# Second-layer input projections: high and low activation halves merged into one wide matmul, with eviction shared by the Scalar and Vector engines

A Trainium2 kernel in raw Bass, reviewed for correctness before it was run.

## The reference

~~~python
import jax, jax.numpy as jnp
from jax import lax
import numpy as np
D_MODEL = 1024
BATCH = 1
SEQ = 256
DEPTH = 2
RET_HEADS = 8
RET_DK = 64
RET_DV = D_MODEL // RET_HEADS
RET_CHUNK = 128
RET_ROPE_BASE = 10000.0
ATT_HD = 64
ATT_HEADS = D_MODEL // ATT_HD
ATT_KV_HEADS = 4
WINDOW = 128
ATT_BLOCK = 128
ROPE_DIMS = ATT_HD // 4
ROPE_THETA = 500000.0
PEER_HEADS = 8
PEER_NKEYS = 128
PEER_EXPERTS = PEER_NKEYS * PEER_NKEYS
PEER_QDIM = 256
PEER_TOPK = 16
PEER_CHUNK = 128
EPS = 1e-6
NEG_INF = -1e30
kernel_name = "hybrid_retention_swa_peer_adaln"
def rmsnorm(x, g):
    xf = x.astype(jnp.float32)
    y = xf * lax.rsqrt(jnp.mean(xf * xf, axis=-1, keepdims=True) + EPS)
    return (y * g.astype(jnp.float32)).astype(x.dtype)
def rotary(t, positions, n_rot, base):
    half = n_rot // 2
    inv = jnp.power(base, -jnp.arange(half, dtype=jnp.float32) * (2.0 / n_rot))
    ang = positions.astype(jnp.float32)[..., None] * inv
    cos = jnp.cos(ang)[:, :, None, :].astype(t.dtype)
    sin = jnp.sin(ang)[:, :, None, :].astype(t.dtype)
    t1 = t[..., :half]
    t2 = t[..., half:n_rot]
    rot = jnp.concatenate([t1 * cos - t2 * sin, t2 * cos + t1 * sin], axis=-1)
    if n_rot == t.shape[-1]:
        return rot
    return jnp.concatenate([rot, t[..., n_rot:]], axis=-1)
def retention(q, k, v):
    B, S, H, dk = q.shape
    dv = v.shape[-1]
    C = RET_CHUNK
    N = S // C
    dt = q.dtype
    k = k * (dk ** -0.5)
    qc = q.reshape(B, N, C, H, dk)
    kc = k.reshape(B, N, C, H, dk)
    vc = v.reshape(B, N, C, H, dv)
    log_g = jnp.log(1.0 - jnp.power(2.0, -5.0 - jnp.arange(H, dtype=jnp.float32)))
    idx = jnp.arange(C, dtype=jnp.float32)
    diff = idx[:, None] - idx[None, :]
    decay = jnp.where(diff >= 0, jnp.exp(log_g[:, None, None] * jnp.maximum(diff, 0.0)), 0.0)
    scores = jnp.einsum('bnchd,bnmhd->bnhcm', qc, kc) * decay.astype(dt)
    inner = jnp.einsum('bnhcm,bnmhe->bnche', scores, vc)
    k_w = jnp.exp(log_g[:, None] * (C - 1.0 - idx)[None, :]).astype(dt)
    kv = jnp.einsum('bnmhd,bnmhe,hm->nbhde', kc, vc, k_w)
    chunk_decay = jnp.exp(log_g * C).astype(kv.dtype)[:, None, None]
    def step(state, kv_i):
        return state * chunk_decay + kv_i, state
    _, prev = lax.scan(step, jnp.zeros((B, H, dk, dv), kv.dtype), kv)
    q_w = jnp.exp(log_g[:, None] * (idx + 1.0)[None, :]).astype(dt)
    cross = jnp.einsum('bnchd,nbhde,hc->bnche', qc, prev, q_w)
    return (inner + cross).reshape(B, S, H, dv)
def head_groupnorm(o, g):
    B, S, H, dv = o.shape
    of = o.astype(jnp.float32)
    mu = jnp.mean(of, axis=-1, keepdims=True)
    var = jnp.mean(jnp.square(of - mu), axis=-1, keepdims=True)
    y = ((of - mu) * lax.rsqrt(var + EPS)).reshape(B, S, H * dv)
    return (y * g.astype(jnp.float32)).astype(o.dtype)
def sliding_window_attention(q, k, v, sinks):
    B, S, HQ, Dh = q.shape
    HKV = k.shape[2]
    G = HQ // HKV
    L = ATT_BLOCK
    N = S // L
    qb = (q * (Dh ** -0.5)).reshape(B, N, L, HKV, G, Dh)
    kb = k.reshape(B, N, L, HKV, Dh)
    vb = v.reshape(B, N, L, HKV, Dh)
    def with_prev(t):
        prev = jnp.concatenate([jnp.zeros_like(t[:, :1]), t[:, :-1]], axis=1)
        return jnp.concatenate([prev, t], axis=2)
    kk = with_prev(kb)
    vv = with_prev(vb)
    s = jnp.einsum('bnqhgd,bnkhd->bnhgqk', qb, kk).astype(jnp.float32)
    qi = jnp.arange(L)[:, None]
    ki = jnp.arange(2 * L)[None, :]
    rel = qi + L - ki
    kpos = jnp.arange(N)[:, None, None] * L - L + ki[None]
    valid = (rel >= 0)[None] & (rel < WINDOW)[None] & (kpos >= 0)
    s = jnp.where(valid[None, :, None, None], s, NEG_INF)
    sink = sinks.astype(jnp.float32).reshape(1, 1, HKV, G, 1, 1)
    m = jnp.maximum(jnp.max(s, axis=-1, keepdims=True), sink)
    p = jnp.exp(s - m)
    p = p / (jnp.sum(p, axis=-1, keepdims=True) + jnp.exp(sink - m))
    o = jnp.einsum('bnhgqk,bnkhd->bnqhgd', p.astype(v.dtype), vv)
    return o.reshape(B, S, HQ * Dh)
def token_mixer(h, positions, w_in, ret_gn_g, sinks, w_out):
    B, S, _ = h.shape
    widths = (RET_HEADS * RET_DK, RET_HEADS * RET_DK, RET_HEADS * RET_DV, RET_HEADS * RET_DV,
              ATT_HEADS * ATT_HD, ATT_KV_HEADS * ATT_HD, ATT_KV_HEADS * ATT_HD, D_MODEL, D_MODEL)
    cuts = [int(c) for c in np.cumsum(widths)[:-1]]
    proj = h @ w_in
    rq, rk, rv, rg, aq, ak, av, gate_a, gate_b = jnp.split(proj, cuts, axis=-1)
    rq = rotary(rq.reshape(B, S, RET_HEADS, RET_DK), positions, RET_DK, RET_ROPE_BASE)
    rk = rotary(rk.reshape(B, S, RET_HEADS, RET_DK), positions, RET_DK, RET_ROPE_BASE)
    ro = retention(rq, rk, rv.reshape(B, S, RET_HEADS, RET_DV))
    ya = head_groupnorm(ro, ret_gn_g) * jax.nn.silu(rg)
    aq = rotary(aq.reshape(B, S, ATT_HEADS, ATT_HD), positions, ROPE_DIMS, ROPE_THETA)
    ak = rotary(ak.reshape(B, S, ATT_KV_HEADS, ATT_HD), positions, ROPE_DIMS, ROPE_THETA)
    yb = sliding_window_attention(aq, ak, av.reshape(B, S, ATT_KV_HEADS, ATT_HD), sinks)
    merged = jax.nn.sigmoid(gate_a) * ya + jax.nn.sigmoid(gate_b) * yb
    return merged @ w_out
def peer(h, wq, k1, k2, u, v):
    B, S, D = h.shape
    H, K, half = PEER_HEADS, PEER_TOPK, PEER_QDIM // 2
    q = (h @ wq).reshape(B, S, H, PEER_QDIM)
    s1 = jnp.einsum('bshd,hnd->bshn', q[..., :half], k1).astype(jnp.float32)
    s2 = jnp.einsum('bshd,hnd->bshn', q[..., half:], k2).astype(jnp.float32)
    v1, i1 = lax.top_k(s1, K)
    v2, i2 = lax.top_k(s2, K)
    cand = (v1[..., :, None] + v2[..., None, :]).reshape(B, S, H, K * K)
    cand_idx = (i1[..., :, None] * PEER_NKEYS + i2[..., None, :]).reshape(B, S, H, K * K)
    top_s, pos = lax.top_k(cand, K)
    experts = jnp.take_along_axis(cand_idx, pos, axis=-1)
    gates = jax.nn.softmax(top_s, axis=-1).astype(h.dtype)
    n_chunk = (B * S) // PEER_CHUNK
    hx = h.reshape(n_chunk, PEER_CHUNK, D)
    ex = experts.reshape(n_chunk, PEER_CHUNK, H * K)
    gx = gates.reshape(n_chunk, PEER_CHUNK, H * K)
    def one_chunk(args):
        xc, ec, gc = args
        act = jax.nn.gelu(jnp.einsum('td,tkd->tk', xc, u[ec]), approximate=False)
        return jnp.einsum('tk,tkd->td', act * gc, v[ec])
    y = lax.map(one_chunk, (hx, ex, gx))
    return y.reshape(B, S, D)
def setup_inputs(seed: int = 0) -> dict:
    key = jax.random.key(seed)
    ks = jax.random.split(key, 18)
    D = D_MODEL
    in_w = 2 * RET_HEADS * RET_DK + 2 * RET_HEADS * RET_DV + ATT_HEADS * ATT_HD + 2 * ATT_KV_HEADS * ATT_HD + 2 * D
    nrm = jax.random.normal
    x = nrm(ks[0], (BATCH, SEQ, D), jnp.float32)
    c = nrm(ks[1], (BATCH, D), jnp.float32)
    positions = (jnp.arange(SEQ, dtype=jnp.int32)[None, :]
                 + jax.random.randint(ks[2], (BATCH, 1), 0, 1024, dtype=jnp.int32))
    ada_w = nrm(ks[3], (DEPTH, D, 6 * D), jnp.float32) * (0.2 * D ** -0.5)
    ada_b = nrm(ks[4], (DEPTH, 6 * D), jnp.float32) * 0.1
    norm1_g = 1.0 + 0.05 * nrm(ks[5], (DEPTH, D), jnp.float32)
    norm2_g = 1.0 + 0.05 * nrm(ks[6], (DEPTH, D), jnp.float32)
    w_in = nrm(ks[7], (DEPTH, D, in_w), jnp.float32) * D ** -0.5
    ret_gn_g = 1.0 + 0.05 * nrm(ks[8], (DEPTH, RET_HEADS * RET_DV), jnp.float32)
    sinks = 0.5 * nrm(ks[9], (DEPTH, ATT_HEADS), jnp.float32)
    w_out = nrm(ks[10], (DEPTH, D, D), jnp.float32) * D ** -0.5
    peer_wq = nrm(ks[11], (DEPTH, D, PEER_HEADS * PEER_QDIM), jnp.float32) * D ** -0.5
    peer_k1 = nrm(ks[12], (DEPTH, PEER_HEADS, PEER_NKEYS, PEER_QDIM // 2), jnp.float32) * (PEER_QDIM // 2) ** -0.5
    peer_k2 = nrm(ks[13], (DEPTH, PEER_HEADS, PEER_NKEYS, PEER_QDIM // 2), jnp.float32) * (PEER_QDIM // 2) ** -0.5
    peer_u = nrm(ks[14], (DEPTH, PEER_EXPERTS, D), jnp.float32) * D ** -0.5
    peer_v = nrm(ks[15], (DEPTH, PEER_EXPERTS, D), jnp.float32) * PEER_HEADS ** -0.5
    final_g = 1.0 + 0.05 * nrm(ks[16], (D,), jnp.float32)
    return {"x": x, "c": c, "positions": positions, "ada_w": ada_w, "ada_b": ada_b,
            "norm1_g": norm1_g, "norm2_g": norm2_g, "w_in": w_in, "ret_gn_g": ret_gn_g,
            "sinks": sinks, "w_out": w_out, "peer_wq": peer_wq, "peer_k1": peer_k1,
            "peer_k2": peer_k2, "peer_u": peer_u, "peer_v": peer_v, "final_g": final_g}
def reference(x, c, positions, ada_w, ada_b, norm1_g, norm2_g, w_in, ret_gn_g, sinks, w_out,
              peer_wq, peer_k1, peer_k2, peer_u, peer_v, final_g):
    cond = jax.nn.silu(c)
    for l in range(DEPTH):
        mod = cond @ ada_w[l] + ada_b[l]
        sh1, sc1, g1, sh2, sc2, g2 = jnp.split(mod, 6, axis=-1)
        h = rmsnorm(x, norm1_g[l]) * (1.0 + sc1[:, None]) + sh1[:, None]
        x = x + g1[:, None] * token_mixer(h, positions, w_in[l], ret_gn_g[l], sinks[l], w_out[l])
        h = rmsnorm(x, norm2_g[l]) * (1.0 + sc2[:, None]) + sh2[:, None]
        x = x + g2[:, None] * peer(h, peer_wq[l], peer_k1[l], peer_k2[l], peer_u[l], peer_v[l])
    return rmsnorm(x, final_g)
_drawn_inputs = setup_inputs
def setup_inputs(seed=0):
    import zlib
    import numpy as np
    out = dict(_drawn_inputs(seed))
    spreads = {}
    factors = {'norm1_g': 5.647, 'norm2_g': 5.557, 'ret_gn_g': 8.0, 'sinks': 32.762}
    for name, (base, spread) in spreads.items():
        noise = np.random.default_rng([zlib.crc32(name.encode()), seed]).standard_normal(out[name].shape)
        drawn = base * np.exp(spread * noise) if base else spread * noise
        out[name] = __import__('jax').numpy.asarray(drawn.astype(out[name].dtype))
    for name, factor in factors.items():
        out[name] = (out[name] * factor).astype(out[name].dtype)
    return out
~~~

## The kernel before

This version passed the check below.

Parts that the change does not touch are left out, as marked.

~~~python
from contextlib import ExitStack
import concourse.bass as bass
import concourse.mybir as mybir
import numpy as np
F32 = mybir.dt.float32
F32R = mybir.dt.float32r
F16 = mybir.dt.float16
I32 = mybir.dt.int32
U32 = mybir.dt.uint32
ALU = mybir.AluOpType
ACT = mybir.ActivationFunctionType
AX_X = mybir.AxisListType.X
ds = bass.ds
P = 128
D = 1024
SEQ = 256
DEPTH = 2
EPS = 1e-6
KC = D // P
TB = SEQ // P
RH, RDK, RDV = 8, 64, 128
AH, AKV, AHD = 16, 4, 64
ATT_SCALE = AHD ** -0.5
RSTD_FACTOR = -0.5 / D
LOW_AT = 4
PH, NKEYS, TOPK = 8, 128, 16
UNITS = TB * PH
REMOVED = -3.0e38
C_RQ, C_RK, C_RV, C_AQ, C_AK, C_AV, C_GB, C_GA, C_RG = 0, 4, 8, 16, 24, 26, 28, 36, 44
V_HALF = 512
N_WIN = 52
N_ROT = 9
GA_RAW = 41
N_WOUT, N_WQ, N_U, N_V = KC, 2 * PH, NKEYS, NKEYS
B_WIN = 0
B_WOUT = B_WIN + N_WIN
B_WQ = B_WOUT + N_WOUT
B_U = B_WQ + N_WQ
B_V = B_U + N_U
N_TOKEN = C_AQ - C_RV + C_GB - C_AV
E_WIN = N_WIN - N_TOKEN
E_WQ, E_U, E_ALL = E_WIN, E_WIN + N_WQ, E_WIN + N_WQ + N_U
N_BLOCKS = B_V + N_V
RING = 4
LONG = 16
N_MOD = 6 * KC
SH1, SC1, G1, SH2, SC2, G2 = range(0, N_MOD, KC)
MOD_FIRST = 2 * KC
MOD_GROUP = 4
MOD_V = G2
MOD_AT = (5, 7, 9, 11, 12, 13, 14, 16, 18, 19, 21, 23, 25, 27, 42, 43, 47, 49, 51, 52, 53, 54, 55, 56)
PE_GROUP = 2
MOD_WIN = MOD_V - MOD_FIRST
assert len(MOD_AT) == MOD_WIN
V_COPIES = 5
SWAPS = 4
BATCH = 8
N_GATE = SEQ // BATCH
POOL_TOK, ACT_TOK = 3, 4
GATE_SCALE = 1024.0
W_PJ = 0
W_DS = W_PJ + N_WIN * SEQ
DW = SEQ + P
W_PT0 = W_DS
W_HF = W_DS + RH * DW
W_SQ = W_HF + KC * SEQ
W_JUNK = W_SQ
W_ROT = W_SQ + 1024
W_DECAY = W_SQ + KC * SEQ
W_S0 = W_DECAY
W_PT1 = W_DECAY
W_TRIG = W_DECAY + RH * DW
W_MASK = W_TRIG + 4 * SEQ
W_VTOK = W_MASK + 2 * P
VW = D + AKV * AHD
W_S1 = W_VTOK + TB * VW
assert W_PT1 + AH * 2 * P == W_MASK and W_S1 + AH * 2 * P <= NKEYS * SEQ
W_QT = 0
W_KT = W_DECAY
W_SCORE = 28672
UNIT_BLOCKS = 5
Q_FIRST = 7
N_EARLY = N_WQ - Q_FIRST
N_U1 = UNIT_BLOCKS * UNITS - N_EARLY
TURN_AT = N_U1 + 2
G_FIRST = N_U1 + 5
FILL_AT = (N_U1 - 3, N_U1 - 2, N_U1 + 1, N_U1 + 2, N_U1 + 3)
M_PROD = N_U1 + 6
N_PROD = N_U - M_PROD
def evicted(m):
    if m >= B_WQ:
        return E_WQ + m - B_WQ
    return m - (C_AQ - C_RV) * (m >= C_AQ) - (C_GB - C_AV) * (m >= C_GB)
def score_heads(j):
    h = 8 * (j // 4) + 4 * (j % 2) + 2 * (j // 2 % 2)
    return h, h + 1
def unit_at(i):
    pair, half, one = i // 4, i // 2 % 2, i % 2
    return PH * half + 2 * pair + one, 2 * pair + half
def gate_after(b):
    return G_FIRST + b * 50 // N_GATE
K_ID, K_ONE, K_IOTA = 0, 128, 256
K_FR, K_FA, K_EPS = 384, 385, 386
K_ALL = 388
V_N1, V_N2, V_GN, V_FIN = 0, 16, 32, 48
V_ADAB = 56
V_SINK = V_ADAB + DEPTH * N_MOD
V_C = V_SINK + DEPTH * AH
V_ALL = V_C + KC
# ... lines 110 to 112 left out
MAGIC = 12582912.0
PI_SAFE = 3.1415925
# ... lines 115 to 128 left out
        self.done(ins)
        self.wait()
    def loop(self, count, per, body, first=0):
        start = self.n
        with self.eng.Fori(first, count) as i:
            self.shift = (i - first) * per if per else 0
            body(i)
            assert self.n - start == per, (self.n - start, per)
        self.n, self.shift = start + (count - first) * per, 0
def build(nc, x, c, positions, consts, decay, mask, vectors, ada, win, wout, wq, keys, u, v, out):
    ctx = ExitStack()
    with ctx:
        def sb(name, shape, dt=F32):
            return ctx.enter_context(nc.sbuf_tensor(name, shape, dt))
        def sem(name):
            return ctx.enter_context(nc.semaphore(name))
        big = sb("big", [P, NKEYS * SEQ])
        xT = sb("xT", [P, KC, SEQ])
        h_hi = sb("h_hi", [P, KC, SEQ], F32R)
        h_lo = sb("h_lo", [P, KC, SEQ], F32R)
        raw = sb("raw", [P, RING, D])
        w_hi = sb("w_hi", [P, 2, D], F32R)
        w_lo = sb("w_lo", [P, 2, D], F32R)
        p_hi = sb("p_hi", [P, 2, SEQ], F32R)
        p_lo = sb("p_lo", [P, 2, SEQ], F32R)
        cond = sb("cond", [P, D])
        hot1 = sb("hot1", [P, 2, BATCH, NKEYS])
        hot2 = sb("hot2", [P, 2, BATCH, NKEYS])
        mod_ring1 = hot2[:].rearrange("p s b n -> p s (b n)")
        con = sb("con", [P, K_ALL])
        vec = sb("vec", [P, V_ALL])
        mod = sb("mod", [P, DEPTH, N_MOD])
        alpha = sb("alpha", [P, KC])
        rt = sb("rt", [P, 3, SEQ])
        mod_sum = sb("mod_sum", [P, 2 * MOD_GROUP])
        small = sb("small", [P, 2, 4, AH])
        moment = sb("moment", [P, 4, TB * RH])
        acted = sb("acted", [P, 2, SEQ])
# ... lines 167 to 170 left out
        ps = ctx.enter_context(nc.psum_tensor("ps", [P, 8, 512], F32))
        trig_dram = nc.dram_tensor("trig_scratch", [P, 4 * SEQ], F32, kind="Internal").ap()
        ident, ones, iota = (con[:, a:a + P] for a in (K_ID, K_ONE, K_IOTA))
        eps = con[:, K_EPS:K_EPS + 1]
        def words(at, *shape):
            n = int(np.prod(shape))
            ap = big[:, at:at + n]
# ... lines 178 to 209 left out
        tw = words(W_HF, 8, SEQ)
        sig = words(W_S1, D)
        turned_at = words(W_S1 + D, 2, SEQ)
        raw_in = [sem(f"raw_in{s}") for s in range(RING)]
        hi_ready, lo_ready, block_done, out_taken = map(sem, ("hi_ready", "lo_ready", "block_done", "out_taken"))
        small_in, vec_in, x_in, c_in, pos_in = map(sem, ("small_in", "vec_in", "x_in", "c_in", "pos_in"))
        act_step, vec_step, unit_step = map(sem, ("act_step", "vec_step", "unit_step"))
        sig_c, cond_ready, angles, trig_made, trig_out, trig_in = map(sem, (
            "sig_c", "cond_ready", "angles", "trig_made", "trig_out", "trig_in"))
        mod_in0 = [sem(f"mod_in0{s}") for s in range(MOD_FIRST)]
        scale_in = [sem(f"scale_in{g}") for g in range(MOD_FIRST // MOD_GROUP)]
        scale_made, cond_t_ready = sem("scale_made"), sem("cond_t_ready")
        mod_in1 = [sem(f"mod_in1{s}") for s in range(2)]
        mod_used = sem("mod_used")
        tables_in = sem("tables_in")
        keys_in = sem("keys_in")
        x_ready, sq_ready, ssq_ready, root_ready, scaled_x, hhi_ready, h_ready = map(sem, (
            "x_ready", "sq_ready", "ssq_ready", "root_ready", "scaled_x", "hhi_ready", "h_ready"))
        swap_in = [sem(f"swap_in{s}") for s in range(2)]
        sin_done, rotated, v_copied = map(sem, ("sin_done", "rotated", "v_copied"))
        ret_scored, ret_decayed, ret_out, ret_copied = map(sem, ("ret_scored", "ret_decayed", "ret_out", "ret_copied"))
        gn_shift = sem("gn_shift")
        gn_mean, gn_sq, gn_std, gn_normed, gn_turned, gn_scaled, gates_in = map(sem, (
            "gn_mean", "gn_sq", "gn_std", "gn_normed", "gn_turned", "gn_scaled", "gates_in"))
        att_taken, mix_done = map(sem, ("att_taken", "mix_done"))
        att_scored, att_max, att_exp, att_prob, att_turned, att_copied, att_out = map(sem, (
            "att_scored", "att_max", "att_exp", "att_prob", "att_turned", "att_copied", "att_out"))
        att_masked = sem("att_masked")
        merged, mhi_ready, mlo_ready = map(sem, ("merged", "mhi_ready", "mlo_ready"))
        score_ready, score_copied = map(sem, ("score_ready", "score_copied"))
        shifted, exped, gates_ready, choice_turned, choices_ready = map(sem, (
            "shifted", "exped", "gates_ready", "choice_turned", "choices_ready"))
        hot1_ready, hot2_pool, hot2_act, hot2_dve, gate_mat, gate_used = map(sem, (
            "hot1_ready", "hot2_pool", "hot2_act", "hot2_dve", "gate_mat", "gate_used"))
        ones_ready, score_used, producted = map(sem, ("ones_ready", "score_used", "producted"))
        phi_ready, plo_ready = map(sem, ("phi_ready", "plo_ready"))
        y_done, y_copied, y_turned = map(sem, ("y_done", "y_copied", "y_turned"))
        result, stored = map(sem, ("result", "stored"))
        EV = E_ALL
        bank = lambda b: ps[:, b, :]
        E, M, Y = (0, 1), (2, 3), (4, 5, 6, 7)
        block = ctx.enter_context(nc.Block())
        @block.sync
        def _(sp):
# ... lines 254 to 261 left out
            def swap(l, g):
                c, half = (2 * g, RDK // 2) if g < 4 else (C_AQ + 2 * (g - 4), AHD // 8)
                ge(sp, rotated, N_ROT * l + g - 1)
                sp.wait_ge(out_taken, l * EV + evicted(c + 1) + 1)
                for at in (0, half, RDK, RDK + half):
                    to = at + half if at % RDK == 0 else at - half
                    sp.dma_start(rot_tmp[to:to + half, g % 2], pj[at:at + half, c:c + 2, :]).then_inc(swap_in[g % 2], 16)
            def mods_first(g, which):
                for a in range(2):
# ... lines 271 to 297 left out
            for l in range(DEPTH):
                base = l * N_BLOCKS
                for q, (count, src) in enumerate(srcs):
# ... lines 301 to 305 left out
                    if q == 0:
                        if l:
                            for j in range(RING):
                                load(src, 0, j, base, l)
                            sp.wait_ge(block_done, l * N_BLOCKS)
                            sp.wait_ge(trig_out, 16)
                            sp.dma_start(words(W_TRIG, 4 * SEQ), trig_dram).then_inc(trig_in, 16)
# ... lines 313 to 329 left out
                    if q == 4 and l + 1 < DEPTH:
                        def both(i):
                            for j in range(RING):
                                load(src, i, j, base, l)
# ... lines 334 to 357 left out
        def _(pool):
            for l in range(DEPTH):
                pool.wait_ge(choices_ready, 2 * (l + 1))
                pool.wait_ge(gates_ready, l + 1)
                def hot(i, first=False):
                    for s in range(2):
                        b = 2 * i + s
# ... lines 365 to 374 left out
        def _(act):
            st = Steps(act, act_step)
            def round_hi(n, j):
                act.wait_ge(raw_in[j], (n - j) * (16 // RING) + 16)
                ge(act, block_done, n - 1)
                nc.scalar.copy(w_hi[:, j % 2, :], raw[:, j, :]).then_inc(hi_ready, 1)
            def take(n, dst, func, j):
                act.wait_ge(block_done, n + 1)
                nc.scalar.activation(dst, bank(E[j % 2])[:, 0:SEQ], func).then_inc(out_taken, 1)
            act.wait_ge(c_in, 16)
            nc.scalar.activation(sig, cond[:], ACT.Sigmoid).then_inc(sig_c, 1)
# ... lines 386 to 417 left out
            for l in range(DEPTH):
                norm(2 * l, SH1, l * N_BLOCKS)
                def copy_v(f):
                    act.wait_ge(block_done, l * N_BLOCKS + C_RV + 4 * (f + 1))
                    for t in range(TB):
                        nc.scalar.copy(vtok[:, t, V_HALF * f:V_HALF * (f + 1)], bank((E, M)[f][t])).then_inc(v_copied, 1)
                def copy_av():
                    act.wait_ge(block_done, l * N_BLOCKS + C_GB)
                    nc.scalar.copy(vtok[:, :, D:VW], bank(M[1]).rearrange("p (t n) -> p t n", t=TB)).then_inc(v_copied, 1)
                def copy_ret(g):
                    act.wait_ge(ret_out, 4 * l + g + 1)
# ... lines 429 to 463 left out
                    last.then_inc(att_exp, 1)
                def copy_p(b, g):
                    act.wait_ge(att_turned, 12 * l + 4 * b + g + 1)
                    if b == 0:
                        o = p_t[0][:, 4 * g:4 * g + 4, 0, :]
                        i_ = bank(M[g % 2]).rearrange("p (h n) -> p h n", h=4)
                    else:
                        o = p_t[1][:, 2 * g:2 * g + 2, :, :]
                        i_ = bank(M[g % 2]).rearrange("p (h k n) -> p h k n", h=2, k=2)
                    nc.scalar.copy(o, i_).then_inc(att_copied, 1)
                def merged_hi(g):
                    act.wait_ge(merged, 4 * l + g + 1)
                    o = h_hi[:, 2 * g:2 * g + 2, :] if g else p_hi[:]
                    nc.scalar.copy(o, hf[:, 2 * g:2 * g + 2, :]).then_inc(mhi_ready, 1)
                for m in range(N_WIN):
                    n = l * N_BLOCKS + m
                    round_hi(n + 2, (m + 2) % RING)
                    func = ACT.Copy if m < GA_RAW else ACT.Sigmoid if m < C_RG else ACT.Silu
                    if not (C_RV <= m < C_AQ or C_AV <= m < C_GB):
                        take(n, pj[:, m:m + 1, :], func, m)
                    if l == 0 and m in (2, 5):
                        a = (m - 2) // 3
                        act.wait_ge(angles, 2 * a + 2)
                        nc.scalar.activation(words(W_TRIG + 2 * a * SEQ, 2 * SEQ), words(W_HF + 2 * a * SEQ, 2 * SEQ), ACT.Sin
                                             ).then_inc(trig_made, 1)
                    if m in (11, 15):
                        copy_v((m - 11) // 4)
                    if m == C_GB - 1:
                        copy_av()
                    if m in (14, 16, 18, 20):
                        copy_ret((m - 14) // 2)
                    if m in (17, 19, 21, 23):
                        square((m - 17) // 2)
                    if m == 23:
                        nc.scalar.activation(moment[:, 3, :], moment[:, 2, :], ACT.Sqrt, bias=eps,
                                             scale=1.0 / RDV).then_inc(gn_std, 1)
                    if 25 <= m < 29:
                        normed(m - 25)
                    if 29 <= m < 33:
                        scaled(m - 29)
                    if 33 <= m < 37:
                        exps(0, m - 33)
                    if 35 <= m < 39:
                        copy_p(0, m - 35)
                    if l == 0 and m == 39:
                        act.wait_ge(trig_out, 16)
                    if 39 <= m < 43:
                        copy_p(1, 2 * (m - 39))
                        copy_p(1, 2 * (m - 39) + 1)
                    if 37 <= m < 41:
                        exps(1, m - 37)
                    if m in (41, 42):
                        gb = pj[:, C_GB + 4 * (m - 41):C_GB + 4 * (m - 40), :]
                        nc.scalar.activation(gb, gb, ACT.Sigmoid).then_inc(gates_in, 1)
                    if m == 43:
                        ga = pj[:, C_GA:GA_RAW, :]
                        nc.scalar.activation(ga, ga, ACT.Sigmoid).then_inc(gates_in, 1)
                    if m == 47:
                        merged_hi(0)
                act.wait_ge(block_done, l * N_BLOCKS + N_WIN)
                for g in (1, 2):
                    merged_hi(g)
                for k in range(N_WOUT - 1):
                    round_hi(l * N_BLOCKS + B_WOUT + k + 2, (k + 2) % RING)
                    if k == 2:
                        merged_hi(3)
                    if k == 2:
                        root_table()
                norm(2 * l + 1, SH2, l * N_BLOCKS + B_WQ)
                def copy_scores(pair):
                    for g in (2 * pair, 2 * pair + 1):
                        act.wait_ge(score_ready, 8 * l + g + 1)
# ... lines 536 to 570 left out
                for m in range(N_U):
# ... lines 572 to 581 left out
                    round_hi(n + 2, (n + 2) % RING)
                    act.wait_ge(block_done, n + 1)
                    if m < M_PROD:
                        o = acts[:, m:m + 1, :]
                    else:
                        if m >= M_PROD + 2:
                            act.wait_ge(producted, l * N_PROD + m - M_PROD - 1)
                        o = acted[:, m % 2:m % 2 + 1, :]
                    nc.scalar.activation(o, bank(E[m % 2])[:, 0:SEQ], ACT.Gelu).then_inc(out_taken, 1)
                    if m == 2:
                        copy_scores(3)
# ... lines 593 to 598 left out
                    if m == N_U1 - 1:
                        act.wait_ge(shifted, l + 1)
                        nc.scalar.activation(res[:, 2, :, :], res[:, 2, :, :], ACT.Exp).then_inc(exped, 1)
                def outputs(i, end=False):
                    for j in range(RING):
                        m = RING * i + j
                        n = l * N_BLOCKS + B_V + m
                        if not (end and j >= 2):
                            act.wait_ge(block_done, n + 1)
                            round_p(m + 2, j % 2)
                        if not (end and (j == 3 or j == 2 and l == DEPTH - 1)):
# ... lines 610 to 614 left out
                for g in range(4):
                    if g < 3:
                        act.wait_ge(y_done, 3 * l + g + 1)
                    else:
                        act.wait_ge(block_done, (l + 1) * N_BLOCKS)
                    nc.scalar.activation(words(W_PJ, 4, 512)[:, g, :], bank(Y[2 * (g % 2) + g // 2]), ACT.Copy,
                                         scale=1.0 / GATE_SCALE).then_inc(y_copied, 1)
# ... lines 622 to 624 left out
        def _(dve):
# ... lines 626 to 628 left out
            def low(n, j):
                dve.wait_ge(hi_ready, n + 1)
                tt(w_lo[:, j % 2, :], raw[:, j, :], w_hi[:, j % 2, :].bitcast(F32), ALU.subtract).then_inc(lo_ready, 1)
            mod_all = mod[:].rearrange("p l n -> p (l n)")
            def mod_block(s, uses):
# ... lines 634 to 678 left out
            def h_low(q, sh, k):
                dve.wait_ge(hhi_ready, KC * q + k + 1)
                stt(h_lo[:, k, :], hf[:, k, :], mod[:, q // 2, sh + k:sh + k + 1], h_hi[:, k, :].bitcast(F32),
                    ALU.add, ALU.subtract).then_inc(h_ready, 1)
            def first_mods(g):
                by_pe = g >= PE_GROUP
                mine = 2 if by_pe else MOD_GROUP
                at = MOD_GROUP * (g % 2)
                for j in range(mine):
                    dve.wait_ge(mod_in0[MOD_GROUP * g + j], 16)
                    row = mod_first[:, MOD_GROUP * g + j, :]
                    nc.vector.tensor_tensor_reduce(row, row, cond[:], 1.0, 0.0, ALU.mult, ALU.add,
                                                   mod_sum[:, at + j:at + j + 1]).then_inc(mod_used, MOD_GROUP // mine)
                if g == 0:
                    dve.wait_ge(vec_in, 16)
# ... lines 694 to 721 left out
            for l in range(DEPTH):
# ... lines 723 to 725 left out
                def rotate(g):
# ... lines 727 to 735 left out
                    st.done(tt(x2, x2, cosb, ALU.mult))
                    tt(rot_tmp[:, g % 2], rot_tmp[:, g % 2], sinb, ALU.mult).then_inc(sin_done, 1)
                    dve.wait_ge(sin_done, N_ROT * l + g + 1)
                    st.wait()
                    tt(x2, x2, rot_tmp[:, g % 2], ALU.add).then_inc(rotated, 1)
                def decayed(h):
                    if h == 0:
                        dve.wait_ge(tables_in, 32 * (l + 1))
                    dve.wait_ge(ret_scored, RH * l + h + 1)
                    tt(ds_t[:, h, :], bank(4 + h % 2)[:, 0:DW], decay_t[:, h, :], ALU.mult).then_inc(ret_decayed, 1)
                def centre(g):
                    dve.wait_ge(ret_copied, 4 * l + g + 1)
                    ts(moment[:, 1, 4 * g:4 * g + 4], moment[:, 0, 4 * g:4 * g + 4], -1.0 / RDV, None, ALU.mult
                       ).then_inc(gn_mean, 1)
                def norm_terms():
                    dve.wait_ge(gn_std, l + 1)
                    st.link(nc.vector.reciprocal(moment[:, 3, :], moment[:, 3, :]))
                    tt(moment[:, 0, :], moment[:, 1, :], moment[:, 3, :], ALU.mult).then_inc(gn_shift, 1)
                sink = vec[:, V_SINK + AH * l:V_SINK + AH * (l + 1)]
                def masked(b, j):
# ... lines 756 to 764 left out
                def shift(b):
                    sm = small[:, b]
                    dve.wait_ge(att_masked, 8 * (TB * l + b + 1))
                    st.done(ts(sm[:, 1, :], sm[:, 0, :], -1.0, None, ALU.mult))
                    tt(sm[:, 3, :], sink, sm[:, 0, :], ALU.subtract).then_inc(att_max, 1)
                def probs(b, g):
                    w = P * (b + 1)
# ... lines 772 to 779 left out
                def take_att(b):
                    dve.wait_ge(att_out, TB * l + b + 1)
                    dve.wait_ge(gates_in, 3 * l + 2)
                    for i in range(2):
                        tt(hf[:, 4 * i:4 * i + 4, P * b:P * (b + 1)],
                           bank((6 if b == 0 else 4) + i).rearrange("p (a t) -> p a t", a=4),
                           pj[:, C_GB + 4 * i:C_GB + 4 * i + 4, P * b:P * (b + 1)], ALU.mult).then_inc(att_taken, 1)
                def merge(g):
                    rg, ga = (pj[:, c + 2 * g:c + 2 * g + 2, :] for c in (C_RG, C_GA))
                    r2, h2 = ro[:, 2 * g:2 * g + 2, :], hf[:, 2 * g:2 * g + 2, :]
                    dve.wait_ge(gates_in, 3 * (l + 1))
                    dve.wait_ge(out_taken, l * EV + evicted(C_RG + 2 * g + 1) + 1)
                    dve.wait_ge(gn_scaled, 4 * l + g + 1)
                    st.link(tt(rg, rg, ga, ALU.mult))
                    st.link(tt(r2, r2, rg, ALU.mult))
                    if g == 0:
                        dve.wait_ge(att_taken, 4 * (l + 1))
                    tt(h2, h2, r2, ALU.add).then_inc(merged, 1)
                def merged_lo(g):
                    h2 = slice(2 * g, 2 * g + 2)
                    hi2, lo2 = (h_hi[:, h2, :], h_lo[:, h2, :]) if g else (p_hi[:], p_lo[:])
                    dve.wait_ge(mhi_ready, 4 * l + g + 1)
                    tt(lo2, hf[:, h2, :], hi2.bitcast(F32), ALU.subtract).then_inc(mlo_ready, 1)
                def mod_at(m):
                    if l == 0 and m in MOD_AT:
                        k = MOD_AT.index(m)
                        mod_block(k % 2, 16 * (k // 2 + 1))
                        if k % 2:
                            mod_bias(MOD_FIRST + k - 1, MOD_FIRST + k + 1)
                for m in range(N_WIN):
                    n = l * N_BLOCKS + m
                    if m:
                        low(n + 1, (m + 1) % RING)
                    if l == 0 and m < 4:
                        angle(m // 2, m % 2)
                    if m in (4, 6, 8, 10):
                        rotate((m - 4) // 2)
                    if m in (11, 13, 15, 17):
                        decayed(m - 11)
                        decayed(m - 10)
                    mod_at(m)
                    if m in (16, 18, 20, 22):
                        centre((m - 16) // 2)
                    if m in (20, 22, 24, 26, 28):
                        rotate(4 + (m - 20) // 2)
                    if m == 25:
                        norm_terms()
                    if 29 <= m < 37:
                        for j in (0, 1):
                            masked((m - 29) // 4, 2 * ((m - 29) % 4) + j)
# ... lines 830 to 852 left out
                for k in range(KC):
                    if k < KC - 2:
                        dve.wait_ge(mix_done, 3 * l + k // 2 + 1)
                    else:
                        dve.wait_ge(block_done, l * N_BLOCKS + B_WQ)
                    stt(xT[:, k, :], bank(4 + k // 2)[:, SEQ * (k % 2):SEQ * (k % 2 + 1)],
                        mod[:, l, G1 + k:G1 + k + 1], xT[:, k, :], ALU.mult, ALU.add).then_inc(x_ready, 1)
                low(l * N_BLOCKS + B_WQ, B_WQ % RING)
                norm(2 * l + 1, V_N2 + KC * l, SC2, SH2, l * N_BLOCKS + B_WQ)
# ... lines 862 to 876 left out
                def next8(val_, idx_, work):
# ... lines 878 to 880 left out
                    us.done(mi(idx_[:, 8:16], val_[:, 8:16], work))
                def unit(at, j):
                    i, group = unit_at(at)
                    if j == 0:
# ... lines 885 to 937 left out
                def weigh(b, products):
                    if b == 0:
                        dve.wait_ge(ones_ready, (l + 1) * ((N_PROD + 3) // 4))
                        dve.wait_ge(out_taken, l * EV + E_U + M_PROD)
                    else:
                        dve.wait_ge(gate_used, l * N_GATE + b)
# ... lines 944 to 947 left out
                    g8 = ps[:, 2 + 2 * (b % 2):4 + 2 * (b % 2), :].rearrange("p h (t i) -> p i h t", t=BATCH // 2)
                    tt(a8, a8, g8, ALU.mult).then_inc(gate_used, 1)
                def product(m, weighed):
                    dve.wait_ge(out_taken, l * EV + E_U + m + 1)
                    if weighed:
                        dve.wait_ge(gate_used, l * N_GATE + weighed)
                    tt(acts[:, m, :], acts[:, m, :], acted[:, m % 2, :], ALU.mult).then_inc(producted, 1)
                def low_p(m, s):
                    dve.wait_ge(phi_ready, l * N_V + m + 1)
# ... lines 957 to 959 left out
                for m in range(N_U):
# ... lines 961 to 970 left out
                    if m == N_U1:
                        dve.wait_ge(exped, l + 1)
                        us.link(nc.vector.tensor_reduce(sums, gt, AX_X, ALU.add))
                        us.link(nc.vector.reciprocal(sums, sums))
                        tt(gt, gt, sums.unsqueeze(2).broadcast_to([P, UNITS, TOPK]), ALU.mult).then_inc(gates_ready, 1)
                    if m == TURN_AT + 1:
                        dve.wait_ge(choice_turned, l + 1)
# ... lines 978 to 997 left out
                n0 = l * N_BLOCKS + B_V
                def outputs(i, ada_on=False, end=False):
                    for j in range(RING):
                        if not (end and j == RING - 1):
# ... lines 1002 to 1010 left out
                    first = (DEPTH * N_MOD - MOD_V) // 2
                    st.loop(first, 1, lambda i: outputs(i, True))
                st.loop(N_V // RING - 1, 0, outputs, first=first)
                outputs(N_V // RING - 1, end=True)
                if l + 1 < DEPTH:
                    gains(l + 1, V_N1 + KC * (l + 1), SC1, 0, KC)
                else:
                    st.link(ts(alpha[:], vec[:, V_FIN:V_FIN + KC], RSTD_FACTOR, None, ALU.mult))
                for k in range(KC):
                    dve.wait_ge(y_turned, KC * l + k + 1)
                    stt(xT[:, k, :], bank(M[k % 2])[:, 0:SEQ], mod[:, l, G2 + k:G2 + k + 1], xT[:, k, :],
                        ALU.mult, ALU.add).then_inc(x_ready, 1)
            rstd_chain(2 * DEPTH)
            for k in range(KC):
                scale(k).then_inc(result, 1)
        @block.tensor
        def _(pe):
            mm, turn = nc.tensor.matmul, nc.tensor.transpose
            def project(n, e, j):
                s = j % 2
                pe.wait_ge(hi_ready, n + 1)
                ge(pe, out_taken, e - 1)
                o = bank(E[s])[:, 0:SEQ]
                for k in range(KC):
                    w = w_hi[:, s, P * k:P * (k + 1)]
                    mm(o, w, h_hi[:, k, :], start=(k == 0), stop=False)
                    mm(o, w, h_lo[:, k, :], start=False, stop=False)
                pe.wait_ge(lo_ready, n + 1)
                for k in range(KC):
                    last = mm(o, w_lo[:, s, P * k:P * (k + 1)], h_hi[:, k, :], start=False, stop=(k == KC - 1))
                last.then_inc(block_done, 1)
            def first_scales(g):
                if g == PE_GROUP:
                    pe.wait_ge(cond_t_ready, 1)
                pe.wait_ge(scale_in[g], 16 * 2)
                for a in range(2):
                    for k in range(KC):
                        last = mm(bank(4 + g - PE_GROUP)[:, a:a + 1], mod_first[:, MOD_GROUP * g + 2 + a, P * k:P * (k + 1)],
                                  cond_t[:, k:k + 1], start=(k == 0), stop=(k == KC - 1))
                last.then_inc(scale_made, 1)
            def project_pair(q, n, e):
                o = [bank(E[s])[:, 0:SEQ] for s in range(2)]
                def with_hi(s, k):
                    mm(o[s], w_hi[:, s, P * k:P * (k + 1)], h_hi[:, k, :], start=(k == 0), stop=False)
                def with_lo(s, k):
                    return mm(o[s], w_hi[:, s, P * k:P * (k + 1)], h_lo[:, k, :], start=False, stop=(k == KC - 1))
                def low_with_hi(s, k):
                    mm(o[s], w_lo[:, s, P * k:P * (k + 1)], h_hi[:, k, :], start=False, stop=False)
# ... lines 1059 to 1070 left out
                pe.wait_ge(h_ready, KC * (q + 1))
                with_lo(0, KC - 1).then_inc(block_done, 1)
                pe.wait_ge(lo_ready, n + 2)
                for k in range(KC):
                    low_with_hi(1, k)
                with_lo(1, KC - 1).then_inc(block_done, 1)
            def stage(l, base, first, count):
                def body(i, first, blocks):
# ... lines 1079 to 1096 left out
            for l in range(DEPTH):
                project_pair(2 * l, l * N_BLOCKS, l * EV)
                def project_v(m):
# ... lines 1100 to 1107 left out
                    for t in range(TB):
                        if f == 0 and q == 0:
                            pe.wait_ge(out_taken, l * EV + C_RV - 1 + t)
                        for c in range(2):
                            part(t, c, w_hi, h_hi)
                            part(t, c, w_hi, h_lo)
                    pe.wait_ge(lo_ready, n + 1)
                    for t in range(TB):
                        for c in range(2):
                            last = part(t, c, w_lo, h_hi)
                    last.then_inc(block_done, 1)
                def project_av(m):
                    n = l * N_BLOCKS + m
# ... lines 1121 to 1134 left out
                    for t in range(TB):
                        for c in range(4):
                            last = part(t, c, w_lo, h_hi)
                    last.then_inc(block_done, 1)
                def ret_score(i):
                    pe.wait_ge(rotated, N_ROT * l + (3 if i < 2 else 4))
# ... lines 1141 to 1202 left out
                        pe.wait_ge(att_masked, 8 * TB * (l + 1))
                    else:
                        pe.wait_ge(gn_scaled, 4 * (l + 1))
                    for h in range(AH):
                        kv = h // (AH // AKV)
                        o = ps[AHD * (h % 2):AHD * (h % 2 + 1), (4 if b else 6) + h // 8, P * (h // 2 % 4):P * (h // 2 % 4 + 1)]
                        for kb in range(b + 1):
                            last = mm(o, vtok[:, kb, D + AHD * kv:D + AHD * (kv + 1)], p_t[b][:, h, kb, :],
                                      start=(kb == 0), stop=(kb == b))
                    last.then_inc(att_out, 1)
                for m in range(2, N_WIN):
                    if C_RV <= m < C_AQ:
                        project_v(m)
                    elif C_AV <= m < C_GB:
                        project_av(m)
                    else:
                        if m in (C_AQ, C_AQ + 1):
                            pe.wait_ge(v_copied, V_COPIES * l + m - C_AQ + 1)
                        project(l * N_BLOCKS + m, l * EV + evicted(m), m % RING)
                    if m in (10, 12, 14, 16):
                        ret_score((m - 10) // 2)
                    if m in (14, 16, 18, 20):
                        ret_sum((m - 14) // 2)
                    if 28 <= m < 32:
                        turn_ret(m - 28)
                    if 29 <= m < 37:
                        att_score((m - 29) // 4, (m - 29) % 4)
                    if 35 <= m < 39:
                        turn_p(0, m - 35)
                    if 39 <= m < 43:
                        turn_p(1, 2 * (m - 39))
                        turn_p(1, 2 * (m - 39) + 1)
                    if m in (40, 43):
                        att_sum((m - 40) // 3)
                pe.wait_ge(att_taken, 4 * (l + 1))
                for k in range(N_WOUT):
                    n = l * N_BLOCKS + B_WOUT + k
# ... lines 1240 to 1257 left out
                    else:
# ... lines 1259 to 1262 left out
                        for m in range(KC):
                            last = part(m, 2)
                    last.then_inc(block_done, 1)
                pe.wait_ge(out_taken, l * EV + E_WIN)
                for k in range(KC):
                    square_sum(2 * l + 1, k)
                project_pair(2 * l + 1, l * N_BLOCKS + B_WQ, l * EV + E_WQ)
                def scores(pair):
                    if pair == 0:
                        pe.wait_ge(keys_in, 16 * (l + 1))
                    pe.wait_ge(out_taken, l * EV + E_WQ + 4 * pair + 4)
                    for g in (2 * pair, 2 * pair + 1):
                        if g >= 2:
# ... lines 1276 to 1318 left out
                def part(s, t, f, which, begin, close):
                    pp, vv = ((p_hi, w_hi), (p_lo, w_hi), (p_hi, w_lo))[which]
                    return mm(bank(Y[2 * t + f]), pp[:, s, P * t:P * (t + 1)], vv[:, s, 512 * f:512 * (f + 1)],
                              start=begin, stop=close, skip_group_check=True)
                def outputs(i, blocks, first=False):
                    for j in range(blocks):
                        m = RING * i + j
# ... lines 1326 to 1329 left out
                        for which in range(3):
# ... lines 1331 to 1334 left out
                            for t in range(TB):
                                for f in range(2):
                                    last = part(s, t, f, which, first and j == 0 and which == 0, False)
                        last.then_inc(block_done, 1)
                outputs(0, RING, first=True)
                with pe.Fori(1, N_V // RING - 1) as i:
# ... lines 1341 to 1386 left out
def kernel(x, c, positions, ada_w, ada_b, norm1_g, norm2_g, w_in, ret_gn_g, sinks, w_out,
# ... lines 1388 to 1435 left out
    for name, a in ins.items():
        a = np.ascontiguousarray(a)
        arrays[f"in_{name}"] = a
        args.append(nc.dram_tensor(f"in_{name}", a.shape, mybir.dt.from_np(a.dtype), kind="ExternalInput").ap())
    out = nc.dram_tensor("out", (P, KC, SEQ), F32, kind="ExternalOutput").ap()
# ... lines 1441 to 1445 left out
~~~

## The change

In the second layer, most input-projection blocks stream `h_hi` and `h_lo` behind a single load of `w_hi`. Each such matmul writes 512 columns and fills both halves of an E bank, so eight matmuls per block replace sixteen. ScalarE copies the correction half into `pj`, and VectorE then adds the main half in place and signals `out_taken`. `h_hi` and `h_lo` become two slices of one tensor so that one access pattern covers both.

~~~diff
--- before.py
+++ after.py
@@ -86,8 +86,10 @@
 G_FIRST = N_U1 + 5
 FILL_AT = (N_U1 - 3, N_U1 - 2, N_U1 + 1, N_U1 + 2, N_U1 + 3)
 M_PROD = N_U1 + 6
 N_PROD = N_U - M_PROD
+def wide(l, m):
+    return l > 0 and (2 <= m < C_RV or C_AQ <= m < C_AV or C_GB <= m < GA_RAW)
 def evicted(m):
     if m >= B_WQ:
         return E_WQ + m - B_WQ
     return m - (C_AQ - C_RV) * (m >= C_AQ) - (C_GB - C_AV) * (m >= C_GB)
@@ -143,10 +145,10 @@
         def sem(name):
             return ctx.enter_context(nc.semaphore(name))
         big = sb("big", [P, NKEYS * SEQ])
         xT = sb("xT", [P, KC, SEQ])
-        h_hi = sb("h_hi", [P, KC, SEQ], F32R)
-        h_lo = sb("h_lo", [P, KC, SEQ], F32R)
+        h_both = sb("h_both", [P, 2, KC, SEQ], F32R)
+        h_hi, h_lo = h_both[:, 0], h_both[:, 1]
         raw = sb("raw", [P, RING, D])
         w_hi = sb("w_hi", [P, 2, D], F32R)
         w_lo = sb("w_lo", [P, 2, D], F32R)
         p_hi = sb("p_hi", [P, 2, SEQ], F32R)
@@ -224,8 +226,9 @@
         tables_in = sem("tables_in")
         keys_in = sem("keys_in")
         x_ready, sq_ready, ssq_ready, root_ready, scaled_x, hhi_ready, h_ready = map(sem, (
             "x_ready", "sq_ready", "ssq_ready", "root_ready", "scaled_x", "hhi_ready", "h_ready"))
+        wide_copied = sem("wide_copied")
         swap_in = [sem(f"swap_in{s}") for s in range(2)]
         sin_done, rotated, v_copied = map(sem, ("sin_done", "rotated", "v_copied"))
         ret_scored, ret_decayed, ret_out, ret_copied = map(sem, ("ret_scored", "ret_decayed", "ret_out", "ret_copied"))
         gn_shift = sem("gn_shift")
@@ -478,9 +481,14 @@
                 for m in range(N_WIN):
                     n = l * N_BLOCKS + m
                     round_hi(n + 2, (m + 2) % RING)
                     func = ACT.Copy if m < GA_RAW else ACT.Sigmoid if m < C_RG else ACT.Silu
-                    if not (C_RV <= m < C_AQ or C_AV <= m < C_GB):
+                    if wide(l, m):
+                        act.wait_ge(block_done, n + 1)
+                        nc.scalar.copy(pj[:, m:m + 1, :], bank(E[m % 2])[:, SEQ:2 * SEQ]).then_inc(wide_copied, 1)
+                    elif not (C_RV <= m < C_AQ or C_AV <= m < C_GB):
+                        if wide(l, m - 1):
+                            act.wait_ge(out_taken, l * EV + evicted(m))
                         take(n, pj[:, m:m + 1, :], func, m)
                     if l == 0 and m in (2, 5):
                         a = (m - 2) // 3
                         act.wait_ge(angles, 2 * a + 2)
@@ -513,8 +521,9 @@
                     if 37 <= m < 41:
                         exps(1, m - 37)
                     if m in (41, 42):
                         gb = pj[:, C_GB + 4 * (m - 41):C_GB + 4 * (m - 40), :]
+                        act.wait_ge(out_taken, l * EV + evicted(GA_RAW))
                         nc.scalar.activation(gb, gb, ACT.Sigmoid).then_inc(gates_in, 1)
                     if m == 43:
                         ga = pj[:, C_GA:GA_RAW, :]
                         nc.scalar.activation(ga, ga, ACT.Sigmoid).then_inc(gates_in, 1)
@@ -805,10 +814,16 @@
                         k = MOD_AT.index(m)
                         mod_block(k % 2, 16 * (k // 2 + 1))
                         if k % 2:
                             mod_bias(MOD_FIRST + k - 1, MOD_FIRST + k + 1)
+                def add_wide(m):
+                    at = [j for j in range(N_WIN) if wide(l, j)].index(m)
+                    dve.wait_ge(wide_copied, at + 1)
+                    tt(pj[:, m, :], pj[:, m, :], bank(E[m % 2])[:, 0:SEQ], ALU.add).then_inc(out_taken, 1)
                 for m in range(N_WIN):
                     n = l * N_BLOCKS + m
+                    if m and wide(l, m - 1):
+                        add_wide(m - 1)
                     if m:
                         low(n + 1, (m + 1) % RING)
                     if l == 0 and m < 4:
                         angle(m // 2, m % 2)
@@ -1025,20 +1040,25 @@
                 scale(k).then_inc(result, 1)
         @block.tensor
         def _(pe):
             mm, turn = nc.tensor.matmul, nc.tensor.transpose
-            def project(n, e, j):
+            def project(n, e, j, both=False):
                 s = j % 2
                 pe.wait_ge(hi_ready, n + 1)
                 ge(pe, out_taken, e - 1)
                 o = bank(E[s])[:, 0:SEQ]
                 for k in range(KC):
                     w = w_hi[:, s, P * k:P * (k + 1)]
-                    mm(o, w, h_hi[:, k, :], start=(k == 0), stop=False)
-                    mm(o, w, h_lo[:, k, :], start=False, stop=False)
+                    if both:
+                        mm(bank(E[s]).rearrange("p (a t) -> p a t", a=2), w, h_both[:, :, k, :], start=(k == 0), stop=False,
+                           skip_group_check=True)
+                    else:
+                        mm(o, w, h_hi[:, k, :], start=(k == 0), stop=False)
+                        mm(o, w, h_lo[:, k, :], start=False, stop=False)
                 pe.wait_ge(lo_ready, n + 1)
                 for k in range(KC):
-                    last = mm(o, w_lo[:, s, P * k:P * (k + 1)], h_hi[:, k, :], start=False, stop=(k == KC - 1))
+                    last = mm(o, w_lo[:, s, P * k:P * (k + 1)], h_hi[:, k, :], start=False, stop=(k == KC - 1),
+                              skip_group_check=both)
                 last.then_inc(block_done, 1)
             def first_scales(g):
                 if g == PE_GROUP:
                     pe.wait_ge(cond_t_ready, 1)
@@ -1217,9 +1237,9 @@
                         project_av(m)
                     else:
                         if m in (C_AQ, C_AQ + 1):
                             pe.wait_ge(v_copied, V_COPIES * l + m - C_AQ + 1)
-                        project(l * N_BLOCKS + m, l * EV + evicted(m), m % RING)
+                        project(l * N_BLOCKS + m, l * EV + evicted(m), m % RING, wide(l, m))
                     if m in (10, 12, 14, 16):
                         ret_score((m - 10) // 2)
                     if m in (14, 16, 18, 20):
                         ret_sum((m - 14) // 2)
~~~

## The check

The check is the build for the chip, then a run in the instruction-level simulator with its race detector on. The run must end, and the outputs must be finite and agree with the reference within bounds. The ways it can end:

A. it passes
B. a data race: two accesses to the same memory (SBUF, PSUM or DRAM) that nothing orders, a PSUM bank conflict among them
C. a semaphore race: a wait that different increments can meet, or an increment or clear that is not ordered with a wait and can change what the wait sees
D. deadlock or hang: instructions wait on each other for ever, whether the build finds the cycle, the simulator stops, or the run times out
E. NaN or inf turns up in an output or on the way
F. wrong values: finite, but they differ from the reference by more than the check allows
G. a read of memory that was never written or still holds another tile's data, or an access out of bounds
H. the build refuses the kernel: no space, an operand or instruction that the hardware rules do not allow, or a check of the builder such as low-precision accumulation
I. the chip stops the program with an error

## The review, before the run

`wide(l, m)` holds only for l = 1, at m = 2..7, 16..25 and 28..40. The loops over `l` and `m` that use it are Python loops, so every engine sees the same set.

**Matmul and PSUM.** `h_both[:, :, k, :]` is [128, 2, 256] and the output view of the bank is also [128, 2, 256]. That is 512 fp32 columns, exactly one bank. `start=(k == 0)` covers the whole bank, so no stale bits survive in either half. The `w_lo` pass then accumulates on columns 0:256 with `start=False`. The first half holds w_hi·h_hi + w_lo·h_hi and the second holds w_hi·h_lo, so the sum is the old result up to rounding. Both halves are written before they are read. The second half never sees `stop=True`. All matmuls of the group pass `skip_group_check`, and the Trainium skill's PSUM page says the last-matmul flag has no effect on hardware.

**Bank reuse.** PE waits `ge(pe, out_taken, e - 1)`.
- Block 28 has evicted(28) = 18, so it needs 17 increments, which includes block 24, the last user of E[0]. Block 29 needs 18, which includes block 25 in E[1].
- `project_v` waits for 7 and then 8, which covers blocks 6 and 7.
- Blocks 16 and 17 also wait on `v_copied`.
- The DVE add waits on `wide_copied`, so `out_taken` covers the ACT read too. ACT and DVE never read one E bank together.

**`out_taken` now has two incrementers.** This place deserves the least trust.
- ACT increments for 0, 1 and 41..51. DVE increments for the wide blocks.
- ACT to DVE: take(1) precedes copy(2) in ACT's queue, and add_wide(2) waits for copy(2) through `wide_copied`.
- DVE to ACT: only m = 41 follows a wide evicted block. There `act.wait_ge(out_taken, l * EV + evicted(m))` waits for all 31 earlier evictions.
- The unevicted gaps 8..15 and 26..27 have DVE on both sides.
- The order is therefore total and no wait is ambiguous.

**`wide_copied` counts.** There are 29 ACT increments, and DVE waits for `at + 1` = 1..29. With DEPTH = 2 only one layer uses it, so no base offset is needed.

**Consumers of `pj`.**
- Blocks 0..7 and 16..25 go through `swap`, which waits for `evicted(c + 1) + 1`. The rotation overwrites `x2`, which the swap reads, so it must follow `swap_in`. That also orders DVE's own add before its rotation.
- The last adds precede the rotations: add_wide(7) at DVE step 8, rotation 3 at step 10; add_wide(25) at 26, rotation 8 at 28.
- Gate blocks 28..40 are read by ACT sigmoids. The added wait on `evicted(GA_RAW)` at m = 41 and 42 covers them, and m = 43 follows in program order. At l = 0 ACT has already issued those increments, so the wait ends.

**Deadlock.**
- At DVE step m, `low(n + 1)` already needed round_hi(m + 1), which ACT issues at step m−1 after block m−1 is done. `add_wide(m - 1)` needs only the copy that follows it.
- The new edge back is ACT step 41 waiting on DVE step 41's first instruction. The visible DVE steps up to 40 need nothing that ACT makes at step 41 or later. `gates_in` is used by `take_att`, whose second increment comes only after block 42, which itself needs DVE step 41.
- The SP swaps wait slightly longer but need no load beyond block c + 3, as before.

**Operands and space.** The add has one PSUM input. The [P,1,256] output against a [P,256] input matches what `take` already passes to `activation`; `scalar.copy` should take the same shapes. `h_both` takes the same bytes as the two old tensors, and slices such as `small[:, b]` are already used. One semaphore more leaves the total near 110.

**Numerics.** Only the fp32 summation order changes. A flipped top-k choice in the second layer is possible but unlikely.

**Remaining doubt.** The simulator's group tracking on the second half, and the DVE steps that are not shown.

A 0.86, B 0.03, C 0.03, D 0.02, E 0.01, F 0.02, G 0.01, H 0.02, I 0.00

Forecast: A

## The result

The version passed the check. It also gave the right result on a Trainium2 chip.

## Which parts matter

Each of these was run through the same check:

- the change without its part at lines 482 to 482 (from `if not (C_RV <= m < C_AQ or C_AV <= m < C_GB):`) of the kernel before: deadlocked ("DeadlockException: Deadlock detected! / simulate(): machine quiescent with 29 timeline(s) still parked — deadlock: /   core 0 I-14493: parked on DeviceAcquire { device: Engine { engine: PE, component: WAIT_STAGE }, role: OTHER, parts: DeviceParts { mask: 65535, mode: 0 } }")
- the change without its part at lines 517 to 811 (from `nc.scalar.activation(gb, gb, ACT.Sigmoid).then_inc(gates_in, 1)`) of the kernel before: deadlocked ("DeadlockException: Deadlock detected! / simulate(): machine quiescent with 43 timeline(s) still parked — deadlock: /   core 0 I-14423: parked on DeviceAcquire { device: Engine { engine: PE, component: WAIT_STAGE }, role: OTHER, parts: DeviceParts { mask: 65535, mode: 0 } }")
- the change without its part at lines 1036 to 1221 (from `mm(o, w, h_hi[:, k, :], start=(k == 0), stop=False)`) of the kernel before: gave wrong values ("output 0 (1, 256, 1024): relative error 7.021e-01 (under 2e-2 is asked for); farthest at (0, 1, 247): 4.809805393218994 for -3.61574125289917")

## Why

The version passed the check, and it also gave the right result on a Trainium2 chip. The three runs with a part left out show that the PE, ACT and DVE parts depend on each other.

**The values.** The wide matmul writes all 512 columns of an E bank. With `start=(k == 0)` on the full-bank view, both halves start fresh. The `w_lo` pass adds to columns 0:256 only, with `start=False`. The first half is then w_hi·h_hi + w_lo·h_hi and the second is w_hi·h_lo. Their sum is the old result apart from summation order.

With the PE part left out, nothing writes the second half for these blocks, yet ACT still copies it. That run gave relative error 7.021e-01, with finite values. The E banks had been written in full earlier (`copy_v` reads whole E banks in the first layer). The ACT copy therefore meets old data, not unwritten memory, and only the comparison with the reference saw it.

**ACT and DVE on one bank.** ACT copies columns 256:512, and DVE then reads columns 0:256 of the same bank. The columns are disjoint but the bank is shared, so order is needed. `dve.wait_ge(wide_copied, at + 1)` supplies it: the wide blocks number 6 + 10 + 13 = 29, with 29 increments against waits for 1 to 29. The add also has only one PSUM input.

With the ACT part left out, nothing increments `wide_copied`. DVE's step m = 3 of the second layer opens with `add_wide(2)`, and the `low` for block 4 comes after it in the same step. Block 4 on PE needs that `lo_ready`. So DVE waits for ACT and PE waits for DVE. The run deadlocked with a PE instruction parked, which fits. The message does not name the source line.

**Bank reuse.** `ge(pe, out_taken, e - 1)` lets PE write an E bank only after the block two evictions back has left. The DVE add now makes that increment, and because it waits for the ACT copy, one count covers both reads.

With the sigmoid wait and the DVE part left out together, only blocks 0 and 1 raise `out_taken` in that layer. Block 4 needs `l * EV` + 3 and the count stays at `l * EV` + 2. That run deadlocked too.

**Two incrementers on `out_taken`.** ACT raises it for blocks 0 and 1, DVE for the wide blocks, and ACT again from block 41.
- ACT to DVE is ordered because `take` of block 1 precedes the first wide copy in ACT's queue.
- DVE to ACT is ordered by `act.wait_ge(out_taken, l * EV + evicted(m))` at block 41, where evicted(41) = 31 is all evictions through block 40.

Without that wait, `take` of block 41 could raise the count before the add of block 40. Block 42, which reuses E[0], needs `l * EV` + 31. It could then start while DVE still reads block 40 there. This was not run.

**Readers of `pj`.** `swap` waits for `evicted(c + 1) + 1`, so it sees summed blocks. The sigmoids at m = 41 to 43 follow ACT's wait for all 31 evictions.

**Not settled.** Neither extra ACT wait was removed alone. In the second layer the sigmoid's wait at m = 41 asks for the count that `take` of block 41 has already met in the same queue. By reading, it adds no order there. No run shows the gain in speed.

## On a chip

The chip run gave the right result, so nothing about the values is left open for that run. The Trainium skill's PSUM page says that two engines in one bank and quadrant are not arbitrated and can return wrong data, so on the chip the ACT copy and DVE add rest on the `wide_copied` wait in the code. The time saved is not shown.

## The review in hindsight

The review forecast A and was right. The deciding step was the treatment of `out_taken` as a count with two incrementers. It found the two hand-overs between ACT and DVE, named the wait that orders each, and concluded "The order is therefore total and no wait is ambiguous." The counts of 29 for `wide_copied` and 17 and 18 for blocks 28 and 29 are correct.

One attribution is right but incomplete. For the gate sigmoids it says "The added wait on `evicted(GA_RAW)` at m = 41 and 42 covers them". In the second layer `take` of block 41 comes earlier in the same ACT step and waits for the same count, so the order already existed.

Its remaining doubt over group tracking on the second half, which never sees `stop=True`, was closed by the pass.

## What to carry to other kernels

When an eviction is split between two engines, let the engine that finishes last make the release increment, and make it wait for the other; both sides must change together, as the two deadlocked runs show. When a semaphore gains a second incrementer, list every hand-over between the two and find the wait that orders it. A PSUM half that no matmul refreshes can hold old finite data, so a missing write may show only as wrong values. The Trainium skill's PSUM page allows a VectorE instruction one PSUM tensor input, so a two-input VectorE add cannot take both halves from PSUM; this kernel copies one half out first.
